# A change to a kernel

A Trainium2 kernel in raw Bass. Each change is traced through the code before it is run; then its result is given, and at the end why.

## The inputs

From the reference program:

~~~python
D_MODEL = 1024
BATCH = 1
SEQ = 512
DEPTH = 1
GRID_W = 64
CTX_LEN = 256
N_DA_HEADS = 4
DA_HEAD_DIM = 64
DA_V_DIM = 2 * DA_HEAD_DIM
QK_WIDTH = N_DA_HEADS * 2 * DA_HEAD_DIM
ATTN_WIDTH = N_DA_HEADS * DA_V_DIM
N_FOURIER_GROUPS = 4
FOURIER_GROUP_DIM = 128
FOURIER_WIDTH = N_FOURIER_GROUPS * FOURIER_GROUP_DIM
MIX_WIDTH = ATTN_WIDTH + FOURIER_WIDTH
IN_PROJ_WIDTH = 2 * QK_WIDTH + ATTN_WIDTH + FOURIER_WIDTH
ROPE_THETA = 10000.0
ROPE_AXIS_DIM = DA_HEAD_DIM // 2
Q_BLOCK = 128
N_GROUPS = 4
EXPERTS_PER_GROUP = 8
N_EXPERTS = N_GROUPS * EXPERTS_PER_GROUP
TOP_K = 2
D_EXPERT = 512
MOE_BLOCK = 128
N_MOD = 6
EPS = 1e-6
SB_HEADS = 8
SB_HEAD_DIM = 64
SB_WIDTH = SB_HEADS * SB_HEAD_DIM
SB_BLOCK = 128
GDN_HEADS = 4
GDN_HEAD_DIM = 128
GDN_WIDTH = GDN_HEADS * GDN_HEAD_DIM
GDN_CHUNK = 64
CONV_K = 4
SPLIT_SIZES = (3 * SB_WIDTH, SB_WIDTH, 3 * GDN_WIDTH, GDN_WIDTH, GDN_HEADS, GDN_HEADS, D_MODEL, D_MODEL)
_drawn_inputs = setup_inputs
def setup_inputs(seed=0):
    out = dict(first_inputs(seed))
    for name, value in second_inputs(seed + 1).items():
        if name != "x":
            out[name + "_2"] = value
    return out
def setup_inputs(seed=0):
    import zlib
    import numpy as np
    out = dict(_drawn_inputs(seed))
    spreads = {}
    factors = {'g_mix_norm': 7.408,
     'g_ffn_norm': 3.528,
     'lambda_q1': 8.0,
     'lambda_k1': 8.0,
     'lambda_k2': 36.392,
     'g_subln': 8.0,
     'b_router_group': 8.0,
     'b_router_expert': 6.302}
    for name, (base, spread) in spreads.items():
        noise = np.random.default_rng([zlib.crc32(name.encode()), seed]).standard_normal(out[name].shape)
        drawn = base * np.exp(spread * noise) if base else spread * noise
        out[name] = __import__('jax').numpy.asarray(drawn.astype(out[name].dtype))
    for name, factor in factors.items():
        out[name] = (out[name] * factor).astype(out[name].dtype)
    return out
~~~

## The kernel

This version passes the check below. Parts that the changes do not touch are left out, as marked.

~~~python
import math
from contextlib import ExitStack
import concourse.bass as bass
from concourse import mybir
import numpy as np
F32 = mybir.dt.float32
I32 = mybir.dt.int32
U32 = mybir.dt.uint32
ALU = mybir.AluOpType
ACT = mybir.ActivationFunctionType
AX = mybir.AxisListType
P = 128
D = 1024
KD = D // P
S = 512
NT = S // P
CTX = 256
NC = CTX // P
# ... lines 19 to 26 left out
NO_TOKEN = 4096
# ... lines 28 to 31 left out
CHUNK = 64
EXP_AND_LOG = 6
LAMBDA_INIT = 0.8 - 0.6 * math.exp(-0.3 * 0)
B_ADA0, B_F, B_ADA1, B_V, B_ADA2, B_Q, B_K, B_WOUT = 0, 4, 5, 9, 10, 14, 15, 16
B_MOE = 18
B_SECOND = B_MOE + 3 * NEXP
SECOND = ["q", "k", "v", "gate_s", "gk", "gv", "gq", "gate_g", "ms0", "w_branch_sb_2", "ms1", "mg0", "w_branch_gdn_2", "mg1"]
RING2 = 4
CLEARED = {"cs": 1, "qscale": 3, "qz": 5, "fill": 6, "xg": 9, "stage": 10, "wab": 11, "qs": 13, "state": 16}
BROADCAST = {"lambda": 1, "gt1": 3, "ffn": 11, "rbias": 12, "postb": 13}
def from_where(**counts):
    out, n = {}, 0
    for name, steps in counts.items():
        out[name] = n
        n += steps
    return out
# ... lines 48 to 54 stand in the diff
def count_steps(kinds):
    out = {}
    for pair in range(2):
        for lv, group in kinds:
            for p in range(2):
                for kind in group:
                    key = (kind, 2 * pair + p) + ((lv,) if lv else ())
                    out[key] = len(out) + 1
    return out
SOLVE_MM = count_steps([(0, ["grow", "kk"]), (0, ["brow", "qk"]), (0, ["k", "v"]), (0, ["u0"])]
                       + [(lv, g) for lv in range(1, 6) for g in (["y"], ["t", "u"] if lv < 5 else ["u"])]
                       + [(0, ["u", "w"])])
SOLVE_DVE = count_steps([(0, ["dec", "egl", "half"]), (0, ["mt", "intra", "qe", "u0"]), (0, ["krhs", "kdec", "vrhs"]), (0, ["t0"])]
                        + [(lv, ["t", "u"] if lv < 5 else ["u"]) for lv in range(1, 6)] + [(0, ["w"])])
STICK_PLAN = []
for _h in range(8):
# ... lines 71 to 120 left out
def program(nc, a, t, out, scratch):
    ctx = ExitStack()
    made = {}
    def sem(name):
        if name not in made:
            made[name] = ctx.enter_context(nc.semaphore(name))
        return made[name]
    with ctx:
        ring = ctx.enter_context(nc.sbuf_tensor("ring", [P, RING, BLK], F32))
        arena = ctx.enter_context(nc.sbuf_tensor("arena", [P, 28560], F32))
# ... lines 131 to 149 left out
        xc = at(4096, NT + NC, D)
# ... lines 151 to 165 left out
        wcs = at(19456, H, 2, P)
# ... lines 167 to 196 left out
        gsub = col(108)
        gsub8 = col(109)
        mhc = modc.rearrange("p q (j m) -> p j q m", j=4)
        h2 = at(4096, NT, D)
        h2T = at(13312, 2, KD, P)
# ... lines 202 to 212 left out
        tabs = at(24320, 3, ROUNDS * NEXP).bitcast(I32)
# ... lines 214 to 219 left out
        dg = rv(176, NT, 4)
        pen = rv(192, NT, 4)
        gm, gi, gs, m1, m2, i1, i2 = (rv(208 + 4 * n, NT) for n in range(7))
        d2, den2, r2, pg, pos = (rv(236 + 4 * n, NT) for n in range(5))
        wgt = col(120, 2 * NT).rearrange("p (k q) -> p k q", k=2)
# ... lines 225 to 234 left out
        rki = rv(1328, 2 * NT).bitcast(I32)
        eki = rv(1336, 2 * NT).bitcast(I32)
        lo = rv(1344, 2 * NT).bitcast(I32)
        hi = rv(1352, 2 * NT).bitcast(I32)
        slot = rv(1360, 2 * NT).bitcast(I32)
        cnt = rv(1376, NEXP)
        val = rv(1408, 2 * NT).bitcast(I32)
        fill = ROT.bitcast(I32)
        flagf = col(130)
        flag = col(131).bitcast(I32)
        xg = at(4096, 2, 512)
# ... lines 246 to 249 left out
        ye = at(8192, 2, 512)
        ixr = at(9216, 2, 1).bitcast(U32)
        ixw = at(9220, 2, 1).bitcast(U32)
# ... lines 253 to 283 left out
        colsab = col(300, 48).rearrange("p (q c h) -> p q c h", q=NT, c=3)
        bg = col(348, 16).rearrange("p (q h) -> p q h", q=NT)
        egc = col(364, 16).rearrange("p (q h) -> p q h", q=NT)
# ... lines 287 to 299 left out
        stage = at(28032, P)
# ... lines 301 to 304 left out
        prew = col(248, KD)
# ... lines 306 to 334 left out
                    yield cols(a["w_in_2"][0], COLS2[name])
                else:
                    yield a[name][0].rearrange("(k p) n -> p k n", p=P)
            for j in range(2):
                yield cols(a["w_out_2"][0], 512 * j)
        def expert_weights(e):
            one = bass.ds(e, 1)
            return (a["w_gate"][0, one].rearrange("a (k p) n -> p (a k) n", p=P),
                    a["w_up"][0, one].rearrange("a (k p) n -> p (a k) n", p=P),
                    a["w_down"][0, one].rearrange("a (k p) n -> p (a k) n", p=P))
        def oz(q):
            return rope.rearrange("p a b -> p (a b)")[:, q * P:(q + 1) * P]
        act_count = [0]
        def act_link(act, ins):
            act_count[0] += 1
            ins.then_inc(sem("act_chain"), 1)
# ... lines 351 to 357 stand in the diff
                nc.scalar.activation(cv[:, n % 2, :], cv[:, n % 2, :], ACT.Exp, scale=-0.5).then_inc(sem("gexp"), 1)
            else:
                nc.scalar.activation(cv[:, n % 2, :], cv[:, n % 2, :], ACT.Exp, scale=-0.5, bias=qscale).then_inc(sem("gexp"), 1)
        def act_prT(act, i):
            act.wait_ge(sem("pr_turned"), i + 1)
            if i >= 1:
                act.wait_ge(sem("o_mm"), i)
            nc.scalar.copy(prT.rearrange("p a b -> p (a b)"), banks(4, NKEY)).then_inc(sem("prT"), 1)
        def act_subln(act, h):
            act.wait_ge(sem("o_mm"), NT * (h + 1))
            for q in range(NT):
                act_link(act, nc.scalar.activation(oh[:, 0:P], ps[:, 6, q * P:(q + 1) * P], ACT.Square,
                                     accum_out=oss[:, q:q + 1]))
            act_link(act, nc.scalar.activation(oln, oss, ACT.Ln, scale=1.0 / P, bias=eps))
            nc.scalar.activation(orstd, oln, ACT.Exp, scale=-0.5).then_inc(sem("rms"), 1)
        @block_.sync
        def _(sp):
# ... lines 375 to 390 left out
            sp.wait_ge(sem("vector_step"), VECTOR_STEP["flag"] + 1)
            more = sp.value_load(flag[0:1, 0:1], min_val=0, max_val=1)
# ... lines 393 to 413 left out
        def _(pool):
            nc.gpsimd.memset(cs, 0.0).then_inc(sem("cleared"), 1)
            nc.gpsimd.memset(eps, EPS).then_inc(sem("cleared"), 1)
            nc.gpsimd.memset(qscale, -0.5 * math.log(P)).then_inc(sem("cleared"), 1)
# ... lines 418 to 420 left out
            for m in range(2):
                o = HD * (1 - m)
                nc.gpsimd.memset(qz[o:o + HD, :, m, :], 0.0).then_inc(sem("cleared"), 1)
# ... lines 424 to 433 left out
            pool.wait_ge(sem("mixa"), H)
            pool.wait_ge(sem("rows_in"), 96)
            flat = rowt.rearrange("p a b -> p (a b)")
            for dst, src in ((gffb, flat[0:1, 0:D]), (gfb, flat[0:1, D:2 * D])):
                nc.gpsimd.partition_broadcast(dst, src, P).then_inc(sem("broadcast"), 1)
            pool.wait_ge(sem("broadcast"), 5)
            for i, (dst, r, j) in enumerate(((gsb, 2, 0), (sh2b, 1, 2), (gt2b, 2, 2))):
                for n in range(2):
                    p0 = 32 * (j + n)
                    nc.gpsimd.partition_broadcast(dst[:, n * 512:n * 512 + 512], modr[p0:p0 + 1, r, :], P).then_inc(sem("broadcast"), 1)
                    pool.wait_ge(sem("broadcast"), 2 * i + n + 6)
            nc.gpsimd.memset(fill, NO_TOKEN).then_inc(sem("cleared"), 1)
            pool.wait_ge(sem("rows_in"), 96)
            nc.gpsimd.partition_broadcast(rbias, rbias[0:1], P).then_inc(sem("broadcast"), 1)
            pool.wait_ge(sem("cleared"), CLEARED["fill"])
# ... lines 449 to 454 stand in the diff
                                        in_=val[:, n:n + 1].bitcast(U32), in_offset=None,
                                        bounds_check=ROUNDS * CAP * NEXP - 1, oob_is_err=False).then_inc(sem("table_set"), 16)
# ... lines 457 to 468 stand in the diff
            def pick(dst, w, k, u):
                nc.gpsimd.tensor_copy(dst[:, u, :], tabs[:, w, bass.ds(k, 1)].bitcast(U32)).then_inc(sem("rows_picked"), 1)
            def gather(u):
                pool.indirect_dma_start(out=xg[:, u, :], out_offset=None, in_=scratch["h2"],
                                        in_offset=bass.IndirectOffsetOnAxis(ap=ixr[:, u, :], axis=0),
                                        bounds_check=last_read, oob_is_err=False).then_inc(sem(f"xg_in_{u}"), 16)
            def scatter(u):
                pool.indirect_dma_start(out=scratch["y"], out_offset=bass.IndirectOffsetOnAxis(ap=ixw[:, u, :], axis=0),
                                        in_=ye[:, u, :], in_offset=None,
                                        bounds_check=last_write, oob_is_err=False).then_inc(sem(f"ye_out_{u}"), 16)
            for u in range(2):
                pick(ixr, 1, u, u)
                pool.wait_ge(sem("rows_picked"), u + 1)
                gather(u)
                scatter(u)
            with pool.Fori(0, NEXP // 2) as i:
                for u in range(2):
                    pool.wait_ge(sem("xg_turned"), 2 * i + (u + 1))
                    pool.wait_ge(sem(f"xg_in_{u}"), 16 * i + 16)
                    pool.wait_ge(sem("vector_step"), VECTOR_STEP["row_numbers"] + 1)
# ... lines 489 to 493 left out
                    pool.wait_ge(sem("vector_step"), VECTOR_STEP["row_numbers"] + 1)
                    pick(ixw, 2, 2 * i + u, u)
                    pool.wait_ge(sem("rows_picked"), 4 * i + (2 * u + 4))
                    pool.wait_ge(sem("ye"), 2 * i + (u + 2))
# ... lines 498 to 502 left out
            more = pool.value_load(flag[0:1, 0:1], min_val=0, max_val=1)
            with pool.If(more > 0):
                with pool.Fori(1, ROUNDS) as r:
                    with pool.Fori(0, NEXP) as e:
                        n = NEXP * r + e - NEXP
                        pick(ixr, 1, r * NEXP + e, 0)
                        pick(ixw, 2, r * NEXP + e, 0)
# ... lines 510 to 516 left out
                        pool.wait_ge(sem("vector_step"), VECTOR_STEP["row_numbers"] + 1)
# ... lines 518 to 521 left out
            nc.gpsimd.memset(wab, 0.0).then_inc(sem("cleared"), 1)
            pool.wait_ge(sem("x3"), NT)
            for m in range(2):
                o = HD * (1 - m)
                pool.wait_ge(sem("cleared"), CLEARED["qs"] - 2 + m)
                nc.gpsimd.memset(qs.rearrange("p (c m) n -> p c m n", m=2)[o:o + HD, :, m, :], 0.0).then_inc(sem("cleared"), 1)
# ... lines 528 to 530 left out
            pool.wait_ge(sem("cleared"), CLEARED["qs"])
# ... lines 532 to 554 left out
            nc.gpsimd.memset(state, 0.0).then_inc(sem("cleared"), 1)
            nc.gpsimd.memset(vE, 0.0).then_inc(sem("cleared"), 1)
            nc.gpsimd.memset(vO, 0.0).then_inc(sem("cleared"), 1)
# ... lines 558 to 560 left out
        def _(act):
# ... lines 562 to 565 left out
            act.wait_ge(sem("vector_step"), VECTOR_STEP["modr_zero"] + 1)
# ... lines 567 to 574 left out
            nc.scalar.activation(ce, c2.rearrange("p m k -> p (m k)"), ACT.Exp, scale=-1.0).then_inc(sem("small_exp"), 1)
            act.wait_ge(sem("block_in_0"), 16)
            act.dma_start(xc[:, 0:NT, :], a["x"][0].rearrange("(q p) n -> p q n", p=P)).then_inc(sem("x_in"), 16)
            act.dma_start(xc[:, NT:NT + NC, :], a["ctx"][0].rearrange("(q p) n -> p q n", p=P)).then_inc(sem("ctx_in"), 16)
            for n in range(NT + NC):
                act.wait_ge(sem("x_in" if n < NT else "ctx_in"), 16)
                act_link(act, nc.scalar.activation(banks(6, D), xc[:, n, :], ACT.Square, accum_out=ss[:, n:n + 1]))
            act.wait_ge(sem("cleared"), CLEARED["qscale"])
            act_link(act, nc.scalar.activation(lnss, ss, ACT.Ln, scale=1.0 / D, bias=eps))
            nc.scalar.activation(rstd, lnss, ACT.Exp, scale=-0.5).then_inc(sem("rms"), 1)
            act.dma_start(rope, t["rope"]).then_inc(sem("more_tables_in"), 16)
            act.dma_start(gsub, a["g_subln"].rearrange("o d -> d o")).then_inc(sem("more_tables_in"), 16)
            act.dma_start(dft_seq, t["dft_seq"]).then_inc(sem("more_tables_in"), 16)
            act.wait_ge(sem("vector_step"), VECTOR_STEP["gains"] + 2)
# ... lines 589 to 592 left out
            act.wait_ge(sem("vector_step"), VECTOR_STEP["lambda_sums"] + 2)
            nc.scalar.activation(lame, lams, ACT.Exp).then_inc(sem("small_exp"), 1)
# ... lines 595 to 620 left out
            for h in range(H):
                for q in range(NT):
                    i = h * NT + q
                    for m in range(2):
# ... lines 625 to 627 left out
                        nc.scalar.activation(ex[:, i % 2, m, :], banks(2 * m, NKEY), ACT.Exp, bias=nmax[:, m:m + 1],
# ... lines 629 to 644 left out
            def turn_inputs(q):
                act.wait_ge(sem("h2"), q + 1)
                act.dma_start(scratch["h2"].rearrange("(q p c) n -> q p (c n)", q=NT, c=2)[q], h2[:, q, :]).then_inc(sem("h2_out"), 16)
                for z in range(2):
                    act.wait_ge(sem("h2_turned"), 2 * q + z + 1)
                    nc.scalar.copy(h2T[:, q % 2, 4 * z:4 * z + 4, :], bank(4 + z).rearrange("p (k n) -> p k n", k=4)).then_inc(sem("h2T"), 1)
            for q in range(NT):
# ... lines 652 to 656 left out
                nc.scalar.activation(rstd[:, q:q + 1], lnss[:, q:q + 1], ACT.Exp, scale=-0.5).then_inc(sem("rms"), 1)
            turn_inputs(NT - 1)
            act.wait_ge(sem("router_diff"), 1)
            nc.scalar.activation(dg, dg, ACT.Exp).then_inc(sem("small_exp"), 1)
            act.wait_ge(sem("router_diff"), 2)
            nc.scalar.activation(d2, d2, ACT.Exp).then_inc(sem("small_exp"), 1)
            act.wait_ge(sem("cleared"), CLEARED["stage"])
            act.wait_ge(sem("tensor_step"), TENSOR_STEP["ranks_mm"] + 1)
            act.dma_start(sq2, t["squares"][:, 6:15, :]).then_inc(sem("sq2_in"), 16)
            act.dma_start(stage[0:48, :], a["conv_w_2"][0].rearrange("i (c p) -> (i c) p", p=P)).then_inc(sem("columns_in"), 16)
            act.dma_start(stage[48:56, :], a["pre_norm_w_2"].rearrange("o (k p) -> (o k) p", p=P)).then_inc(sem("columns_in"), 16)
# ... lines 668 to 670 left out
            for name in ("ye", "more_ye", "more_done"):
                act.sem_inc(sem(name), 1)
            with act.Fori(0, NEXP // 2) as i:
                for u in range(2):
                    act.wait_ge(sem("blocks_used"), 6 * i + (B_MOE + 3 * u + 1))
                    nc.scalar.activation(ge[:, 0, :], bank(2, 256), ACT.Exp, scale=-1.0).then_inc(sem("gate_exp"), 1)
            more = act.value_load(flag[0:1, 0:1], min_val=0, max_val=1)
            with act.If(more > 0):
                with act.Fori(0, (ROUNDS - 1) * NEXP) as n:
                    act.wait_ge(sem("more_gate"), n + 1)
                    nc.scalar.activation(ge[:, 0, :], bank(2, 256), ACT.Exp, scale=-1.0).then_inc(sem("gate_exp"), 1)
            for kind, q in NORMS:
# ... lines 683 to 686 left out
                nc.scalar.activation(out_[:, q:q + 1], logs[:, q:q + 1], ACT.Exp, scale=-0.5).then_inc(sem("rms"), 1)
            act.wait_ge(sem("cleared"), CLEARED["wab"])
# ... lines 689 to 696 left out
            for k in range(KD):
                act.wait_ge(sem("h3_turned"), k + 1)
                act.wait_ge(sem("vector_step"), VECTOR_STEP["prew"] + 1)
                nc.scalar.activation(h3T[:, k, :], bank(k % 4), ACT.Copy, scale=prew[:, k:k + 1]).then_inc(sem("h3T"), 1)
            def rows_ab(act):
                act.wait_ge(sem("columns_in"), 80)
                nc.scalar.activation(nea[0:4], alog[0:4], ACT.Exp).then_inc(sem("small_exp"), 1)
                act.wait_ge(sem("vector_step"), VECTOR_STEP["dt_abs"] + 1)
                act_link(act, nc.scalar.activation(trow2[0:4], trow2[0:4], ACT.Exp, scale=-1.0))
                nc.scalar.activation(trow2[0:4], trow2[0:4], ACT.Ln, bias=ONES[0:4, 0:1]).then_inc(sem("small_exp"), 1)
                act.wait_ge(sem("vector_step"), VECTOR_STEP["rows_zero"] + 1)
                nc.scalar.activation(trow[32:36], ps[32:36, 0, :], ACT.Exp, scale=-1.0).then_inc(sem("small_exp"), 1)
                act.wait_ge(sem("vector_step"), VECTOR_STEP["to_last"] + 1)
                nc.scalar.activation(rows[64:68], trow[0:4], ACT.Exp).then_inc(sem("rows"), 1)
            act.wait_ge(sem("cleared"), CLEARED["qs"])
# ... lines 712 to 722 left out
            def act_z(h):
                for n, kb in enumerate(reversed(range(NT))):
                    act.wait_ge(sem("stick_mm"), 4 * h + n + 1)
                    act_link(act, nc.scalar.activation(ezz[kb], bank(kb, S - kb * P), ACT.Abs))
                    act_link(act, nc.scalar.activation(ezz[kb], ezz[kb], ACT.Exp, scale=-1.0))
                    nc.scalar.activation(ezz[kb], ezz[kb], ACT.Ln, bias=ONES[:, 0:1]).then_inc(sem("stick_ln"), 1)
            def act_suffix(h):
                if h:
                    act.wait_ge(sem("stick_o"), h)
                for n, kb in enumerate(reversed(range(NT))):
                    act.wait_ge(sem("stick_sum"), 4 * h + n + 1)
                    nc.scalar.activation(azz[kb], bank(kb, S - kb * P), ACT.Exp).then_inc(sem("stick_probs"), 1)
            def act_fill(f):
# ... lines 736 to 741 left out
                if f >= 2:
                    act.wait_ge(sem("silu_done"), f - 1)
                nc.scalar.activation(cv[:, f % 2, :], src, ACT.Exp, scale=-1.0).then_inc(sem("silu_exp"), 1)
            for what, n in STICK_PLAN:
                if what == "z":
                    act_z(n)
                elif what == "suffix":
                    act_suffix(n)
                elif what == "fill":
                    act_fill(n)
            def act_merge(f):
                if f % 4 < 3:
                    act.wait_ge(sem("merge_mm"), f + 1 - (f + 1) // 4)
                else:
                    act.wait_ge(sem("blocks_used"), B_SECOND + (9, 11)[f // 4])
                act_link(act, nc.scalar.activation(merged[:, f, :], bank(4 + 2 * (f % 2)), ACT.Exp, scale=-1.0))
                act_link(act, nc.scalar.activation(merged[:, f, :], merged[:, f, :], ACT.Ln, bias=ONES[:, 0:1]))
                nc.scalar.activation(merged[:, f, :], merged[:, f, :], ACT.Exp, scale=-1.0).then_inc(sem("merge_exp"), 1)
# ... lines 760 to 767 stand in the diff
                if n >= 2:
                    act.wait_ge(sem("gss_mm"), n - 1)
                nc.scalar.activation(cu[:, n % 2, :], src, ACT.Square).then_inc(sem("gsq"), 1)
                if n >= 1:
# ... lines 772 to 777 stand in the diff
                    act.wait_ge(sem("solve_mm"), SOLVE_MM["grow", h])
                    if pair:
                        act.wait_ge(sem("solve_dve"), SOLVE_DVE["qe", h - 2])
                    nc.scalar.activation(egrow[:, p, :], bank(2 * p), ACT.Exp).then_inc(sem("egrow"), 1)
                    act.wait_ge(sem("solve_dve"), SOLVE_DVE["dec", h])
                    d_ = dec[:, p, :, :].rearrange("p a b -> p (a b)")
                    nc.scalar.activation(d_, d_, ACT.Exp).then_inc(sem("dec_exp"), 1)
                for n in range(4):
                    merge_at("solve", pair, n)
                for lv in range(1, 6):
                    for p in range(2):
                        n = (5 * pair + lv - 1) * 2 + p
                        act.wait_ge(sem("solve_mm"), SOLVE_MM["y", 2 * pair + p, lv])
                        if lv > 1:
                            act.wait_ge(sem("solve_mm"), SOLVE_MM["u", 2 * pair + p, lv - 1])
                        nc.scalar.copy(Yl[:, p, :, :].rearrange("p a b -> p (a b)"), bank(2 * p + 1)).then_inc(sem("yl"), 1)
# ... lines 794 to 806 left out
            nc.scalar.activation(ors2, oln2, ACT.Exp, scale=-0.5).then_inc(sem("rms"), 1)
            act.wait_ge(sem("og_turned"), H)
            act.dma_start(prow[0:1, :], a["post_norm_w_2"]).then_inc(sem("prow_in"), 16)
            for n in range(KD, 2 * KD):
# ... lines 811 to 817 left out
                nc.scalar.activation(sig[:, n % 2, 0, :], bank(2 * (f % 4)), ACT.Exp, scale=-1.0).then_inc(sem("merge_exp"), 1)
            act.wait_ge(sem("merged"), KD)
            for q in range(NT):
# ... lines 821 to 823 left out
                nc.scalar.activation(frs[:, q:q + 1], fln[:, q:q + 1], ACT.Exp, scale=-0.5).then_inc(sem("rms"), 1)
        @block_.tensor
        def _(pe):
# ... lines 827 to 839 left out
            pe.wait_ge(sem("vector_step"), VECTOR_STEP["silu_c"] + 1)
# ... lines 841 to 849 left out
            pe.wait_ge(sem("vector_step"), VECTOR_STEP["normed"] + NT + NC)
            pe.wait_ge(sem("vector_step"), VECTOR_STEP["wcs"] + 2)
            for k in range(KD):
# ... lines 853 to 859 left out
                for n in range(NC):
# ... lines 861 to 872 left out
            for n in range(2 * NT):
                if n >= 2:
                    pe.wait_ge(sem("fcs"), n - 1)
                for g in range(2):
                    gg = 2 * (n % 2) + g
                    mm = pe.matmul(ps[:, 4 + n % 2, g * 256:(g + 1) * 256], fT[:, gg, n // 2 * P:(n // 2 + 1) * P],
                                   wcs[:, gg, :, :].rearrange("p a b -> p (a b)"), start=True, stop=True)
# ... lines 880 to 883 left out
            for n in range(KT):
                if n >= 2:
                    pe.wait_ge(sem("v"), n - 1)
                src, o = (hcT, n) if n < NC else (hT, n - NC)
# ... lines 888 to 892 left out
            pe.wait_ge(sem("more_tables_in"), 48)
# ... lines 894 to 902 left out
            pe.wait_ge(sem("more_tables_in"), 48)
# ... lines 904 to 928 left out
            pe.wait_ge(sem("cleared"), CLEARED["qz"])
# ... lines 930 to 973 left out
            def route(q):
# ... lines 975 to 977 left out
                for z in range(2):
                    if q:
                        pe.wait_ge(sem("h2T"), 2 * q + z - 1)
# ... lines 981 to 983 left out
                pe.wait_ge(sem("h2T"), 2 * q + 2)
                for k in range(KD):
                    mm = pe.matmul(ps[:, 6, q * 36:q * 36 + 36], h2T[:, q % 2, k, :], wr[:, k, :], start=k == 0, stop=k == KD - 1)
# ... lines 987 to 1000 left out
            pe.wait_ge(sem("vector_step"), VECTOR_STEP["chosen"] + 1)
# ... lines 1002 to 1004 left out
            def turn_rows(u):
                for k in range(4):
                    mm = pe.transpose(ps[:, u, k * P:(k + 1) * P], xg[:, u, k * P:(k + 1) * P], IDENT)
# ... lines 1008 to 1025 left out
            pe.wait_ge(sem("vector_step"), VECTOR_STEP["slots"] + 1)
            pe.wait_ge(sem("xg_in_0"), 16)
            turn_rows(0)
            with pe.Fori(0, NEXP // 2) as i:
                for u in range(2):
# ... lines 1031 to 1041 left out
                    pe.wait_ge(sem("ye"), 2 * i + (u + 1))
                    down(ring[:, 3 * u + 2, :].rearrange("p (k n) -> p k n", k=4), "blocks_used")
            more = pe.value_load(flag[0:1, 0:1], min_val=0, max_val=1)
# ... lines 1045 to 1062 left out
            pe.wait_ge(sem("cleared"), CLEARED["stage"])
            pe.transpose(ps[:, 7, 0:P], stage, IDENT).then_inc(sem("tensor_step"), 1)
# ... lines 1065 to 1081 left out
            for n in range(12):
                if n == 8:
                    pe.wait_ge(sem("wab_in"), 32)
                    pe.wait_ge(sem("cleared"), CLEARED["wab"])
# ... lines 1086 to 1100 left out
                    pe.wait_ge(sem("fill_out"), f - 2)
# ... lines 1102 to 1128 left out
            pe.wait_ge(sem("cleared"), CLEARED["qs"])
# ... lines 1130 to 1145 left out
                        pe.wait_ge(sem("fill_out"), 20)
# ... lines 1147 to 1166 left out
                pe.matmul(bank(GSS[n % 3]), ONES, cu[:, n % 2, :], start=True, stop=True).then_inc(sem("gss_mm"), 1)
                merge_at("norm", n)
            pe.wait_ge(sem("gnormed"), 2 * H)
            for pair in range(H // 2):
                for p in range(2):
# ... lines 1172 to 1175 left out
                    else:
                        pe.wait_ge(sem("colsab"), 2)
# ... lines 1178 to 1247 left out
            pe.wait_ge(sem("cleared"), CLEARED["state"])
# ... lines 1249 to 1313 left out
        def _(dve):
            count = [0]
            def link(ins):
                count[0] += 1
                ins.then_inc(sem("dve_chain"), 1)
                dve.wait_ge(sem("dve_chain"), count[0])
            nc.vector.memset(modr, 0.0).then_inc(sem("vector_step"), 1)
            dve.wait_ge(sem("small_exp"), SMALL_EXP["c_exp"] + 1)
            link(nc.vector.tensor_scalar(cden, ce, 1.0, None, ALU.add))
            link(nc.vector.reciprocal(ce, cden))
            dve.wait_ge(sem("cleared"), CLEARED["cs"])
            dve.wait_ge(sem("c_in"), 32)
            nc.vector.tensor_tensor(cs[:, :, 0:2].rearrange("p k m -> p m k"), c2, ce.rearrange("p (m k) -> p m k", m=2), ALU.mult)\
                .then_inc(sem("vector_step"), 1)
            dve.wait_ge(sem("rms"), RMS["rstd"] + 1)
            for n in range(NT + NC):
                nc.vector.tensor_scalar(xc[:, n, :], xc[:, n, :], rstd[:, n:n + 1], None, ALU.mult).then_inc(sem("vector_step"), 1)
# ... lines 1331 to 1334 left out
            link(nc.vector.tensor_copy(modc.rearrange("p a b -> p (a b)"), bank(1)))
            for m in range(2):
                nc.vector.scalar_tensor_tensor(out=gain[:, m, :].rearrange("p (j q) -> p j q", j=2), in0=mhc[:, 2:4, :, m], scalar=1.0,
                                               in1=mhc[:, 0:2, :, 2], op0=ALU.add, op1=ALU.mult).then_inc(sem("vector_step"), 1)
            dve.wait_ge(sem("tensor_step"), TENSOR_STEP["wcs_mm"] + 1)
            for z in range(2):
                nc.vector.tensor_copy(wcs[:, :, z, :], bank(2 + z).rearrange("p (g d) -> p g d", g=H)).then_inc(sem("vector_step"), 1)
            dve.wait_ge(sem("vector_step"), VECTOR_STEP["gains"] + 2)
            for k in range(KD):
                dve.wait_ge(sem("x_turned"), k + 1)
                nc.vector.tensor_scalar(hT[:, k, :], bank(2 + k % 3), gain[:, 0, k:k + 1], mhc[:, k // 4, k % 4, 0:1],
                                        ALU.mult, ALU.add).then_inc(sem("hT"), 1)
            dve.wait_ge(sem("broadcast"), BROADCAST["lambda"])
            for n in range(2):
                nc.vector.tensor_tensor_reduce(lamp[:, n, :], lamb[:, 2 * n, :], lamb[:, 2 * n + 1, :], 1.0, 0.0, ALU.mult, ALU.add,
                                               lams[:, n:n + 1]).then_inc(sem("vector_step"), 1)
# ... lines 1351 to 1358 stand in the diff
                else:
                    dve.wait_ge(sem("blocks_used"), B_F + 1)
                nc.vector.tensor_copy(fT[:, g, :], bank(g % 2)).then_inc(sem("fT"), 1)
            for r, blk in ((1, B_ADA1), (2, B_ADA2)):
                dve.wait_ge(sem("blocks_used"), blk + 4)
                nc.vector.tensor_tensor(modr[:, r, :], bank(5 + r), modr[:, r, :], ALU.add).then_inc(sem("mod_rows"), 1)
            for g in range(H):
                dve.wait_ge(sem("mixf_mm"), g + 1)
                nc.vector.tensor_copy(mix_fou[:, g, :], bank(2 + g % 2)).then_inc(sem("mixf"), 1)
            for n in range(2 * H):
                dve.wait_ge(sem("qraw"), n + 1)
                dve.wait_ge(sem("more_tables_in"), 48)
                nc.vector.tensor_tensor(qcos, qraw[:, n % 2, :], rope[:, 0, :], ALU.mult).then_inc(sem("qcos"), 1)
                dve.wait_ge(sem("rotary_mm"), n + 1)
                link(nc.vector.tensor_tensor(bank(2 + n % 2), bank(2 + n % 2), rope[:, 1, :], ALU.mult))
                if n < H:
                    for m in range(2):
                        o = slice(HD * m, HD * (m + 1))
                        last = nc.vector.tensor_tensor(qz[o, n, m, :], ps[o, 2 + n % 2, :], qcos[o, :], ALU.add)
                        last.then_inc(sem("rotary_q"), 1)
                else:
# ... lines 1380 to 1385 stand in the diff
                    if i >= 1:
                        dve.wait_ge(sem("exps"), 2 * (i - 1) + m + 1)
                    nc.vector.tensor_reduce(nmax[:, m:m + 1], banks(2 * m, NKEY), AX.X, ALU.max, negate=True).then_inc(sem("score_max"), 1)
            def scales(i):
                dve.wait_ge(sem("exps"), 2 * i + 2)
                if i >= 1:
                    dve.wait_ge(sem("map1_scaled"), i)
                link(nc.vector.reciprocal(rz, zsum[:, 2 * (i % 2):2 * (i % 2) + 2]))
                nc.vector.tensor_tensor(rz[:, 1:2], rz[:, 1:2], lam, ALU.mult).then_inc(sem("pr_scales"), 1)
            def combine(i):
                dve.wait_ge(sem("map1_scaled"), i + 1)
                nc.vector.scalar_tensor_tensor(out=ex[:, i % 2, 0, :], in0=ex[:, i % 2, 0, :], scalar=rz[:, 0:1],
                                               in1=ex[:, i % 2, 1, :], op0=ALU.mult, op1=ALU.add).then_inc(sem("weights"), 1)
                dve.wait_ge(sem("weights"), i + 1)
            def norm_o(h):
                dve.wait_ge(sem("rms"), RMS["orstd"] + h + 1)
# ... lines 1402 to 1406 left out
            def mix_o(h):
                dve.wait_ge(sem("o_turned"), h + 1)
                nc.vector.tensor_scalar(mix_att[:, h, :], bank(7), gsub8, None, ALU.mult).then_inc(sem("mixa"), 1)
# ... lines 1410 to 1453 left out
            link(nc.vector.tensor_reduce(gm, G, AX.X, ALU.max))
            tt(dg, G, over(gm, NGRP), ALU.subtract).then_inc(sem("router_diff"), 1)
            link(tt(ogr, G, over(gm, NGRP), ALU.is_equal))
            link(nc.vector.scalar_tensor_tensor(out=cg, in0=ogr, scalar=-99.0, in1=grp_no, op0=ALU.mult, op1=ALU.add))
            link(nc.vector.tensor_reduce(gi, cg, AX.X, ALU.min))
            link(tt(ogr, cg, over(gi, NGRP), ALU.is_equal))
            link(nc.vector.tensor_scalar(pen, ogr, -1.0, 1e30, ALU.add, ALU.mult))
            link(tt(Em.rearrange("p q (g e) -> p q g e", g=NGRP), E_.rearrange("p q (g e) -> p q g e", g=NGRP), over(pen, EPG), ALU.add))
            for O, m in ((O1, m1), (O2, m2)):
                link(nc.vector.tensor_reduce(m, Em, AX.X, ALU.max))
                link(tt(O, Em, over(m, NEXP), ALU.is_equal))
                link(nc.vector.scalar_tensor_tensor(out=Ec, in0=O, scalar=-99.0, in1=exp_no, op0=ALU.mult, op1=ALU.add))
                link(nc.vector.tensor_reduce(i1, Ec, AX.X, ALU.min))
                link(tt(O, Ec, over(i1, NEXP), ALU.is_equal))
                if O is O1:
                    link(nc.vector.scalar_tensor_tensor(out=Em, in0=O1, scalar=-3e30, in1=Em, op0=ALU.mult, op1=ALU.add))
            link(tt(As, O1, O2, ALU.add))
            link(nc.vector.memset(pre[:, 0, :], 0.0))
# ... lines 1472 to 1486 stand in the diff
                link(tt(tmpR, Rk, O, ALU.mult))
                link(nc.vector.tensor_reduce(rk[:, k, :], tmpR, AX.X, ALU.add))
                link(tt(tmpR, exp_no, O, ALU.mult))
                link(nc.vector.tensor_reduce(ek[:, k, :], tmpR, AX.X, ALU.add))
            link(nc.vector.tensor_copy(rki, rk.rearrange("p a b -> p (a b)")))
            link(nc.vector.tensor_copy(eki, ek.rearrange("p a b -> p (a b)")))
            link(nc.vector.tensor_scalar(lo, rki, CAP - 1, 8, ALU.bitwise_and, ALU.logical_shift_left))
# ... lines 1494 to 1503 stand in the diff
            link(tt(tabs[:, 1, :], tabs[:, 1, :], half, ALU.bitwise_or))
            link(nc.vector.tensor_scalar(tabs[:, 2, :], tabs[:, 0, :], 1, None, ALU.logical_shift_left))
            tt(tabs[:, 2, :], tabs[:, 2, :], half, ALU.bitwise_or).then_inc(sem("vector_step"), 1)
            def rows_out(u):
                nc.vector.tensor_copy(xeT[:, u, :, :].rearrange("p a b -> p (a b)"), bank(u)).then_inc(sem("xeT"), 1)
            def hidden(u, chain):
                nc.vector.tensor_scalar(ge[:, 1, :], ge[:, 0, :], 1.0, None, ALU.add).then_inc(sem("silu_steps"), 1)
                dve.wait_ge(sem("silu_steps"), chain + 1)
                nc.vector.reciprocal(ge[:, 2, :], ge[:, 1, :]).then_inc(sem("silu_steps"), 1)
                dve.wait_ge(sem("silu_steps"), chain + 2)
                nc.vector.tensor_tensor(ge[:, 3, :], ge[:, 2, :], bank(2, 256), ALU.mult).then_inc(sem("silu_steps"), 1)
                dve.wait_ge(sem("silu_steps"), chain + 3)
            def hidden_out(u):
                nc.vector.tensor_tensor(he[:, u, :], ge[:, 3, :], bank(3, 256), ALU.mult).then_inc(sem("hidden"), 1)
            def hidden_turned(u):
                nc.vector.tensor_copy(heT.rearrange("p a b -> p (a b)"), bank(4, 256)).then_inc(sem("heT"), 1)
            def result(u, signal):
                tt(ye[:, u, :], bank(6), gt2s, ALU.mult).then_inc(sem(signal), 1)
# ... lines 1522 to 1526 left out
            with dve.Fori(0, NEXP // 2) as i:
                for u in range(2):
# ... lines 1529 to 1538 left out
                    result(u, "ye")
            more = dve.value_load(flag[0:1, 0:1], min_val=0, max_val=1)
# ... lines 1541 to 1559 left out
            for q in range(NT):
                dve.wait_ge(sem(f"y_in_{q // 2}"), 32)
                y0, y1 = ygo[:, q, 0, :], ygo[:, q, 1, :]
                link(nc.vector.scalar_tensor_tensor(out=x1[:, q, :], in0=y0, scalar=wgt[:, 0, q:q + 1], in1=x1[:, q, :], op0=ALU.mult, op1=ALU.add))
                nc.vector.scalar_tensor_tensor(out=x1[:, q, :], in0=y1, scalar=wgt[:, 1, q:q + 1], in1=x1[:, q, :], op0=ALU.mult, op1=ALU.add)\
# ... lines 1565 to 1573 left out
            nc.vector.tensor_copy(small[:, 200:256], ps[:, 7, 0:56]).then_inc(sem("vector_step"), 1)
# ... lines 1575 to 1579 left out
            def silu_end(f):
# ... lines 1581 to 1583 left out
                link(nc.vector.reciprocal(x_, x_))
                if f < 4:
                    tt(osb[:, f, :], bank(5 + f % 3), x_, ALU.mult).then_inc(sem("fill_out"), 1)
                    dve.wait_ge(sem("fill_out"), f + 1)
                elif f >= 16:
                    tt(gg[:, f - 16, :], bank(5 + f % 3), x_, ALU.mult).then_inc(sem("fill_out"), 1)
                    dve.wait_ge(sem("fill_out"), f + 1)
# ... lines 1591 to 1593 left out
                nc.vector.memset(tick, 0.0).then_inc(sem("silu_done"), 1)
                dve.wait_ge(sem("silu_done"), f + 1)
# ... lines 1596 to 1612 left out
                    ins.then_inc(sem("fill_out"), 1)
                    dve.wait_ge(sem("fill_out"), f + 1)
# ... lines 1615 to 1621 left out
            nc.vector.memset(rows, 0.0).then_inc(sem("vector_step"), 1)
# ... lines 1623 to 1627 left out
            nc.vector.scalar_tensor_tensor(out=trow2[0:4], in0=trow[0:4], scalar=-1.0, in1=trow[0:4], op0=ALU.mult, op1=ALU.max).then_inc(sem("vector_step"), 1)
            dve.wait_ge(sem("small_exp"), SMALL_EXP["dt_ln"] + 1)
            dve.wait_ge(sem("small_exp"), SMALL_EXP["alog_exp"] + 1)
# ... lines 1631 to 1634 left out
            dve.wait_ge(sem("small_exp"), SMALL_EXP["beta_exp"] + 1)
            link(nc.vector.tensor_scalar(trow[32:36], trow[32:36], 1.0, None, ALU.add))
            nc.vector.reciprocal(rows[32:36], trow[32:36]).then_inc(sem("rows"), 1)
            chunked = rows[0:4].rearrange("p (c n) -> p c n", n=CHUNK)
            tt(trow[0:4].rearrange("p (c n) -> p c n", n=CHUNK), chunked[:, :, CHUNK - 1:CHUNK].to_broadcast([4, S // CHUNK, CHUNK]),
               chunked, ALU.subtract).then_inc(sem("vector_step"), 1)
            for what, n in STICK_PLAN:
                if what == "z":
                    dve_z(n)
                elif what == "fill":
                    dve_fill(n)
                elif what == "attend":
                    dve_attend(n)
            silu_end(19)
            def dve_merge(f):
                dve.wait_ge(sem("merge_exp"), f + 1)
                tt(merged[:, f, :], merged[:, f, :], bank(5 + 2 * (f % 2)), ALU.mult).then_inc(sem("merge_out"), 1)
            def merge_at(*point):
                if point in MERGE_AT and MERGE_AT[point] % 3 == 2:
# ... lines 1654 to 1668 stand in the diff
                return x.to_broadcast([P, NT, P])
            for pair in range(H // 2):
                for p in range(2):
                    h = 2 * pair + p
                    dve.wait_ge(sem("solve_mm"), SOLVE_MM["grow", h])
                    dve.wait_ge(sem("egrow"), h + 1)
                    for q in range(NT):
                        ins = nc.vector.tensor_scalar(dec[:, p, q, :], ps[:, 2 * p, q * P:(q + 1) * P], colsab[:, q, 0, h:h + 1], 0.0,
                                                      ALU.subtract, ALU.min)
                    ins.then_inc(sem("solve_dve"), 1)
                    nc.vector.tensor_copy(egl[:, h, :], egrow[:, p, CHUNK - 1:S:CHUNK]).then_inc(sem("solve_dve"), 1)
                    dve.wait_ge(sem("dec"), h + 1)
                    dve.wait_ge(sem("solve_mm"), SOLVE_MM["kk", h])
                    tt(MT[:, p, :, :], tiles(bank(2 * p + 1)), dec[:, p, :, :], ALU.mult).then_inc(sem("solve_dve"), 1)
                merge_at("solve", pair, 0)
                for p in range(2):
# ... lines 1685 to 1696 left out
                for p in range(2):
                    h = 2 * pair + p
                    dve.wait_ge(sem("solve_mm"), SOLVE_MM["k", h])
                    tt(rhs[:, p, :, P:2 * P], tiles(bank(2 * p)), by_row(bg[:, :, h:h + 1]), ALU.mult).then_inc(sem("solve_dve"), 1)
                    tt(tiles(gk[:, h, :]), tiles(bank(2 * p)), by_row(colsab[:, :, 2, h:h + 1]), ALU.mult).then_inc(sem("solve_dve"), 1)
                    dve.wait_ge(sem("solve_mm"), SOLVE_MM["v", h])
                    tt(rhs[:, p, :, 0:P], tiles(bank(2 * p + 1)), by_row(colsab[:, :, 1, h:h + 1]), ALU.mult).then_inc(sem("solve_dve"), 1)
# ... lines 1704 to 1708 left out
                for lv in range(1, 6):
                    for p in range(2):
                        h = 2 * pair + p
                        if lv < 5:
                            dve.wait_ge(sem("solve_dve"), SOLVE_DVE[("t0", h) if lv == 1 else ("t", h, lv - 1)])
                            dve.wait_ge(sem("solve_mm"), SOLVE_MM["t", h, lv])
                            tt(Tm[:, p, :, :], Tm[:, p, :, :], tiles(bank(2 * p)), ALU.subtract).then_inc(sem("solve_dve"), 1)
# ... lines 1716 to 1718 left out
                        tt(Um[:, p, :, :], Um[:, p, :, :], tiles(bank(2 * p + 1)), ALU.subtract).then_inc(sem("solve_dve"), 1)
# ... lines 1720 to 1723 left out
            def square_sums(q):
                dve.wait_ge(sem("og"), 2 * q + 2)
                link(tt(ogs, og[:, q, :], og[:, q, :], ALU.mult))
                nc.vector.tensor_reduce(oss2[:, 4 * q:4 * q + 4], ogs.rearrange("p (h n) -> p h n", h=H), AX.X, ALU.add).then_inc(sem("oss2"), 1)
                dve.wait_ge(sem("oss2"), q + 1)
            dve.wait_ge(sem("cleared"), CLEARED["state"])
            for c in range(S // CHUNK):
# ... lines 1731 to 1734 left out
                tt(vp[o].rearrange("p (h n) -> p h n", h=H), gv[o].rearrange("p h (q n) -> p h q n", q=NT)[:, :, c // 2, :],
                   ps[o, 0, :].rearrange("p (h n) -> p h n", h=H), ALU.subtract).then_inc(sem("chunk_new"), 1)
# ... lines 1737 to 1755 left out
            for n in range(KD, 2 * KD):
# ... lines 1757 to 1760 left out
                link(nc.vector.reciprocal(s1, s1))
# ... lines 1762 to 1775 left out
def kernel(**inputs):
# ... lines 1777 to 1788 left out
    scratch = {
        "h2": nc.dram_tensor("experts_inputs", (2 * S, D // 2), F32, kind="Internal").ap(),
        "y": nc.dram_tensor("experts_results", (4 * S, D // 2), F32, kind="Internal").ap(),
        "table": nc.dram_tensor("slots", (CAP * ROUNDS * NEXP, 1), U32, kind="Internal").ap(),
# ... lines 1793 to 1796 left out
~~~

## The check

Each version is built for the chip and then run in the instruction-level simulator with its race detector on. The run must end, and the outputs must be finite and agree with the reference within bounds. A version can fail by a data race, a semaphore race, a deadlock, NaN or inf, wrong values, a read of memory that it has not written, or a refusal by the build. The simulator fills memory that was never written with NaN and refuses most reads of bytes that still belong to an earlier tile.

## Change 1, to the kernel above

~~~diff
--- before.py
+++ after.py
@@ -48,7 +48,7 @@
 RMS = from_where(rstd=1, orstd=H, rstd1=NT, rstd2=2 * NT, ors2=1, frs=NT)
 SMALL_EXP = from_where(c_exp=1, lambda_exp=1, router_exp=2, alog_exp=1, dt_ln=1, beta_exp=1, egc=1)
 TENSOR_STEP = from_where(mod_turned=1, wcs_mm=1, logits=1, ranks_mm=1, stage_turned=1, ab_mm=1, rows_turned=1)
-VECTOR_STEP = from_where(modr_zero=1, silu_c=1, normed=NT + NC, gains=2, wcs=2, lambda_sums=2, chosen=1, flag=1, slots=1, row_numbers=1, prew=1, rows_zero=1, dt_abs=1, to_last=1)
+VECTOR_STEP = from_where(modr_zero=1, silu_c=1, normed=NT + NC, gains=2, wcs=2, lambda_sums=2, chosen=1, slots=1, flag=1, row_numbers=1, prew=1, rows_zero=1, dt_abs=1, to_last=1)
 NORMS = [("final", 0), ("final", 1), ("second", 0), ("final", 2), ("second", 1), ("final", 3), ("second", 2), ("second", 3)]
 def at_norm(kind, q):
     return NORMS.index((kind, q)) + 1
@@ -351,7 +351,9 @@
             act.wait_ge(sem("act_chain"), act_count[0])
         def act_norm(act, n):
             act.wait_ge(sem("gss_mm"), n + 1)
-            if n >= 2:
+            if n < 2:
+                act.wait_ge(sem("silu_done"), 19 + n)
+            else:
                 act.wait_ge(sem("gnormed"), n - 1)
             act_link(act, nc.scalar.activation(cv[:, n % 2, :], bank(GSS[n % 3]), ACT.Ln, bias=eps))
             if n < H:
@@ -449,6 +451,13 @@
             table = scratch["table"]
             pool.dma_start(table.rearrange("(p n) o -> p (n o)", p=P), fill.bitcast(U32)).then_inc(sem("table_empty"), 16)
             pool.wait_ge(sem("table_empty"), 16)
+            pool.wait_ge(sem("h2_out"), 16 * NT)
+            pool.wait_ge(sem("h2T"), 2 * NT)
+            nc.gpsimd.memset(xg, 0.0).then_inc(sem("cleared"), 1)
+            nc.gpsimd.memset(ye, 0.0).then_inc(sem("cleared"), 1)
+            nc.gpsimd.memset(ixw.bitcast(I32), NO_TOKEN).then_inc(sem("cleared"), 1)
+            nc.gpsimd.memset(stage, 0.0).then_inc(sem("cleared"), 1)
+            pool.wait_ge(sem("cleared"), CLEARED["xg"])
             pool.wait_ge(sem("vector_step"), VECTOR_STEP["slots"] + 1)
             for n in range(2 * NT):
                 pool.indirect_dma_start(out=table, out_offset=bass.IndirectOffsetOnAxis(ap=slot[:, n:n + 1].bitcast(U32), axis=0),
@@ -457,12 +466,6 @@
             pool.wait_ge(sem("table_set"), 32 * NT)
             for n in range(2):
                 pool.dma_start(tabs[64 * n:64 * n + 64, 0, :].bitcast(U32), table.rearrange("(p n) o -> p (n o)", p=CAP)).then_inc(sem("table_in"), 16)
-            pool.wait_ge(sem("h2_out"), 16 * NT)
-            nc.gpsimd.memset(xg, 0.0).then_inc(sem("cleared"), 1)
-            nc.gpsimd.memset(ye, 0.0).then_inc(sem("cleared"), 1)
-            nc.gpsimd.memset(ixw.bitcast(I32), NO_TOKEN).then_inc(sem("cleared"), 1)
-            nc.gpsimd.memset(stage, 0.0).then_inc(sem("cleared"), 1)
-            pool.wait_ge(sem("cleared"), CLEARED["xg"])
             pool.wait_ge(sem("vector_step"), VECTOR_STEP["row_numbers"] + 1)
             last_read = pool.to_reg(2 * S - 1)
             last_write = pool.to_reg(4 * S - 1)
@@ -760,8 +763,6 @@
             def merge_at(*point):
                 if point in MERGE_AT and MERGE_AT[point] % 3 == 2:
                     act_merge(MERGE_AT[point] // 3)
-            act.wait_ge(sem("colsab"), 1)
-            nc.scalar.activation(egc, colsab[:, :, 0, :], ACT.Exp).then_inc(sem("small_exp"), 1)
             for n in range(2 * H):
                 src = (gk, gq)[n // H][:, n % H, :]
                 act.wait_ge(sem("silu_done"), 16)
@@ -772,6 +773,8 @@
                     act_norm(act, n - 1)
                 merge_at("norm", n)
             act_norm(act, 2 * H - 1)
+            act.wait_ge(sem("colsab"), 1)
+            nc.scalar.activation(egc, colsab[:, :, 0, :], ACT.Exp).then_inc(sem("small_exp"), 1)
             for pair in range(H // 2):
                 for p in range(2):
                     h = 2 * pair + p
@@ -1351,8 +1354,6 @@
             dve.wait_ge(sem("small_exp"), SMALL_EXP["lambda_exp"] + 1)
             link(nc.vector.tensor_tensor(lam, lame[:, 1:2], lame[:, 0:1], ALU.subtract))
             link(nc.vector.tensor_scalar(lam, lam, -LAMBDA_INIT, None, ALU.add))
-            dve.wait_ge(sem("more_tables_in"), 48)
-            link(nc.vector.tensor_scalar(gsub8, gsub, 1.0 - LAMBDA_INIT, None, ALU.mult))
             for g in range(H):
                 if g < H - 1:
                     dve.wait_ge(sem("f_mm"), g + 1)
@@ -1380,6 +1381,8 @@
                     last = nc.vector.tensor_tensor(kT[:, n - H, CTX:NKEY], bank(2 + n % 2), qcos, ALU.add)
                     last.then_inc(sem("rotary_q"), 1)
                 dve.wait_ge(sem("rotary_q"), 2 * (n + 1) if n < H else 2 * H + n + 1 - H)
+            dve.wait_ge(sem("more_tables_in"), 48)
+            link(nc.vector.tensor_scalar(gsub8, gsub, 1.0 - LAMBDA_INIT, None, ALU.mult))
             def maxima(i):
                 for m in range(2):
                     dve.wait_ge(sem("scores"), 2 * i + m + 1)
@@ -1472,15 +1475,6 @@
             for q in range(NT):
                 link(tt(pre[:, q + 1, :], pre[:, q, :], As[:, q, :], ALU.add))
             nc.vector.memset(i2, 0.0).then_inc(sem("vector_step"), 1)
-            dve.wait_ge(sem("small_exp"), SMALL_EXP["router_exp"] + 1)
-            link(nc.vector.tensor_reduce(gs, dg, AX.X, ALU.add))
-            link(nc.vector.reciprocal(pg, gs))
-            tt(d2, m2, m1, ALU.subtract).then_inc(sem("router_diff"), 1)
-            dve.wait_ge(sem("small_exp"), SMALL_EXP["router_exp"] + 2)
-            link(nc.vector.tensor_scalar(den2, d2, 1.0, None, ALU.add))
-            link(nc.vector.reciprocal(r2, den2))
-            link(tt(wgt[:, 0, :], pg, r2, ALU.mult))
-            link(tt(wgt[:, 1, :], wgt[:, 0, :], d2, ALU.mult))
             dve.wait_ge(sem("tensor_step"), TENSOR_STEP["ranks_mm"] + 1)
             link(nc.vector.tensor_copy(Rk, bank(0, P).rearrange("p (q e) -> p q e", q=NT)))
             for k, O in enumerate((O1, O2)):
@@ -1494,10 +1488,19 @@
             link(nc.vector.tensor_scalar(hi, rki, 6, 5, ALU.logical_shift_right, ALU.logical_shift_left))
             link(tt(lo, lo, hi, ALU.bitwise_or))
             link(nc.vector.tensor_copy(val, rcon[:, 2, 0:2 * NT]))
+            tt(slot, lo, eki, ALU.bitwise_or).then_inc(sem("vector_step"), 1)
             link(nc.vector.reduce_max(flagf, bank(1, NEXP), AX.X))
             link(nc.vector.tensor_scalar(flagf, flagf, float(CAP), None, ALU.is_gt))
             nc.vector.tensor_copy(flag, flagf).then_inc(sem("vector_step"), 1)
-            tt(slot, lo, eki, ALU.bitwise_or).then_inc(sem("vector_step"), 1)
+            dve.wait_ge(sem("small_exp"), SMALL_EXP["router_exp"] + 1)
+            link(nc.vector.tensor_reduce(gs, dg, AX.X, ALU.add))
+            link(nc.vector.reciprocal(pg, gs))
+            tt(d2, m2, m1, ALU.subtract).then_inc(sem("router_diff"), 1)
+            dve.wait_ge(sem("small_exp"), SMALL_EXP["router_exp"] + 2)
+            link(nc.vector.tensor_scalar(den2, d2, 1.0, None, ALU.add))
+            link(nc.vector.reciprocal(r2, den2))
+            link(tt(wgt[:, 0, :], pg, r2, ALU.mult))
+            link(tt(wgt[:, 1, :], wgt[:, 0, :], d2, ALU.mult))
             dve.wait_ge(sem("table_in"), 32)
             half = rcon[:, 3, 0:1].bitcast(I32).to_broadcast([P, ROUNDS * NEXP])
             link(nc.vector.tensor_scalar(tabs[:, 1, :], tabs[:, 0, :], -2, None, ALU.bitwise_and))
@@ -1654,15 +1657,15 @@
                     dve_merge(MERGE_AT[point] // 3)
             dve.wait_ge(sem("tensor_step"), TENSOR_STEP["rows_turned"] + 1)
             nc.vector.tensor_copy(colsab, bank(1).rearrange("p (q c w) -> p q c w", q=NT, w=32)[:, :, 0:3, 0:H]).then_inc(sem("colsab"), 1)
-            dve.wait_ge(sem("colsab"), 1)
-            dve.wait_ge(sem("small_exp"), SMALL_EXP["egc"] + 1)
-            tt(bg, egc, colsab[:, :, 1, :], ALU.mult).then_inc(sem("colsab"), 1)
-            dve.wait_ge(sem("colsab"), 2)
             for n in range(2 * H):
                 dve.wait_ge(sem("gexp"), n + 1)
                 g_ = (gk, gq)[n // H][:, n % H, :]
                 tt(g_, g_, cv[:, n % 2, :], ALU.mult).then_inc(sem("gnormed"), 1)
                 merge_at("norm", n)
+            dve.wait_ge(sem("colsab"), 1)
+            dve.wait_ge(sem("small_exp"), SMALL_EXP["egc"] + 1)
+            tt(bg, egc, colsab[:, :, 1, :], ALU.mult).then_inc(sem("colsab"), 1)
+            dve.wait_ge(sem("colsab"), 2)
             def tiles(x):
                 return x.rearrange("p (q n) -> p q n", q=NT)
             def by_row(x):
~~~

### Trace

1. The diff in order.
   - `VECTOR_STEP`: `slots` before `flag`.
   - `act_norm`: for n<2, a wait on `silu_done` 19+n guarding `cv`.
   - Pool: memsets of `xg`, `ye`, `ixw`, `stage` moved before the `slots` wait, with a new `h2T` wait of 8; the old block is removed.
   - ACT: `egc` moved after the norms.
   - DVE: `gsub8` moved after rotary; router weights moved after `flag`; `slot` now increments before `flag`; `bg` moved after the norms.

2. Step counts. DVE now runs `memset(i2...)` (chosen), `tt(slot...)`, `tensor_copy(flag...)`, then the last `tabs` operation. The table reads chosen, slots, flag, row_numbers, so the order matches. `val` and the inputs of `slot` are linked before the increment. SP's `flag` wait now counts one further and still lands on the flag copy.

3. Does PE overwrite bank 1 before `reduce_max(flagf, bank(1, NEXP))`? PE waits for slots, which now fires before that read. The transposes also need `xg_in_0` >= 16. The gather that raises it follows Pool's `row_numbers` wait, and DVE reaches that increment after the linked reduction. `turn_rows(0)` writes bank 0 and `turn_rows(1)` writes bank 1, both behind the chain. PE's flag load stands after it too. Closed for the printed writers.

4. Router exchange. ACT takes `router_diff` 1, exponentiates `dg`, then waits for 2. DVE raises 2 after flag, having waited only for small_exp router_exp+1. ACT then gives +2. Neither slots nor flag needs the second exponential, so there is no cycle. `dg` is rv(176..191), `m1` and `m2` start at rv(220) and rv(224), `d2` at rv(236); printed later writes start at rv(1328). The addresses of `Rk`, `tmpR`, `rk` and `ek` are left out.

5. Early memsets. `xg` covers words 4096–5119, inside `h2` (4096–8191). Its readers are ACT's DMAs, closed by `h2_out` 64, and PE's transposes. The last transposes give `h2_turned` 8, ACT copies them and raises `h2T` 8, which Pool awaits. DVE wrote `h2` before those readers. `ye` is 8192–9215 and `ixw` 9220–9221; `stage` is 28032–28159. Printed overlap is the old `xc` only, dead since the normed transposes. Other tenants are on left-out lines.

6. `cleared` values: fill 6, then xg 7, ye 8, ixw 9, stage 10. The order and the constants are unchanged. Pool's new waits need ACT's `turn_inputs(NT - 1)`, which precedes both router waits on ACT, so no cycle forms.

7. Does ACT's `sq2` load now run early? `cleared` 10 no longer implies that the slot scatters ended. ACT must still pass `router_diff` 2 and ranks_mm, and `cleared` 10 still follows `table_empty`, so the source `fill` has been read. `slot` and `val` may be read by scatters meanwhile; the place of `sq2` is left out, and no printed line shows an overlap.

8. `act_norm`. `silu_end(f)` raises `silu_done` and waits for f+1, through `silu_end(19)`: total 20. At n=0, 19 means f=18 has finished with `cv[:, 0]`; at n=1, 20 means f=19 has finished with `cv[:, 1]`. At n=2 the wait is `gnormed` 1, at n=7 it is 6. DVE reaches 20 before its norm loop, with no dependence on this ACT code. Both values are reachable.

9. The removed early `colsab` wait also delayed the squares. `gsq` 1 now needs `silu_done` 16, whose fills have written `gk` and `gq` by then. The first `gss_mm` can precede DVE's copy of bank 1 into `colsab`. `GSS` is left out; a collision would need bank 1, or a bank still being read, in it. PE's lines before that matmul are also left out. This remains the open place.

10. `egc` and `bg`. ACT writes `egc` after `act_norm(7)`, which needs `gnormed` 6; DVE waits for it after `gnormed` 8. `gexp` 8 precedes `egc` on ACT, so this advances. `small_exp` still ends with egc. PE waits for `gnormed` 8, then `colsab` 2, which DVE raises without needing that pair work. `bg` is first read in the later `rhs` product, behind the wait for 2.

11. `gsub8`: `more_tables_in` 48 stands before the scaling, which is linked, and the only printed reader is `mix_o`, later. The fT copies lose a wait but use no loaded table.

12. Weighing: the counts agree, no cycle appears, and each visible reuse has an order. The riskiest new access is the memset of `xg` over `h2`, closed by `h2_out` and `pool.wait_ge(sem("h2T"), 2 * NT)`. The remaining risk is a left-out tenant or GSS bank, which would be a data race. The forecast is a pass.

Verdict before the run: it passes the check (chance of passing: 73 in 100).

### Result

The version passed the check.

## Why change 1 passed

A near version failed with a data race:

~~~text
RaceCondition: Single-core race (core 0)
WRITE(arena) without proper synchronization with prior op READ(arena) which is DVE instruction #677, but this WRITE is only synchronized with DVE instructions through #674.
Prior Instruction I-5637 : DVE TensorTensor wait:S[dve_chain]>=193 out=[dt.float32@ring_set+19456:[[24576, 128], [1, 512]]] in=[dt.float32@ps_set+2560:[[4096, 128], [1, 512]], dt.float32@arena_set+14336:[[28560, 128], [1, 512]]] op=AluOpType.mult  update:S[fill_out]++1
[cut]
~~~

From that version to this one:

~~~diff
--- before.py
+++ after.py
@@ -352,5 +352,7 @@
         def act_norm(act, n):
             act.wait_ge(sem("gss_mm"), n + 1)
-            if n >= 2:
+            if n < 2:
+                act.wait_ge(sem("silu_done"), 19 + n)
+            else:
                 act.wait_ge(sem("gnormed"), n - 1)
             act_link(act, nc.scalar.activation(cv[:, n % 2, :], bank(GSS[n % 3]), ACT.Ln, bias=eps))
~~~

The easiest place to break is the reuse of `cv`. The silu fills keep their values there until DVE's final multiply, and `act_norm` then writes `cv[:, n % 2, :]`.

Before the change, ACT passed `act.wait_ge(sem("colsab"), 1)` ahead of the whole norm loop. DVE raises that count only after `silu_end(19)`, so both halves were free. The change puts this wait behind `act_norm(act, 2 * H - 1)`. The remaining `silu_done` waits, 16 and the 18 (f - 1) that `act_fill` passes for f = 19, cover neither fill 18 nor fill 19.

The added `act.wait_ge(sem("silu_done"), 19 + n)` restores the order for half 0 with 19 (fill 18); for half 1 it waits for 20 (fill 19). From n = 2 on, `gnormed` n − 1 guards the half.

The near version lacks exactly this wait. Its message names a DVE multiply that updates `fill_out` and reads `ps_set+2560`, which is bank 5 (2560 / 512), and `arena_set+14336`. Among fills 16 to 19, `bank(5 + f % 3)` is bank 5 only for 18. The racing write is cut off; it is likely the first Ln of `act_norm`, into `cv[:, 0, :]`.

The deciding rule comes from the message: a write must be synchronized with every earlier read of those bytes, here through #677, not only #674.

The trace in hindsight. The forecast was right. Step 8 decided it: `silu_done` 19 and 20 match fills 18 and 19, total 20, and `gnormed` 1 to 6 guards n = 2 to 7. The near version's message bears this out. Step 12 ranked another access as riskiest, while the near failure lay in the reuse closed by step 8.

Step 9 rested on left-out lines (`GSS`, PE's lines before the norm matmuls, the fills' outputs), as did parts of steps 3, 4, 5 and 7. The pass settles those doubts for the simulator's check only; a chip is not run.

To carry over. When a wait is moved behind a loop on one engine, list each buffer in the loop that the wait also protected, and check that another wait covers its last reader, with the count worked out for each half of a double buffer.
